# A change to a kernel

A Trainium2 kernel in raw Bass. Each change is traced through the code before it is run; then its result is given, and at the end why.

## The inputs

From the reference program:

~~~python
D_MODEL = 1024
BATCH = 1
SEQ = 512
DEPTH = 2
N_MIXERS = 2
HEAD_DIM_A = 64
DIL_GROUPS = ((128, 1), (512, 4), (2048, 16))
HEADS_PER_GROUP_A = 6
N_HEADS_A = HEADS_PER_GROUP_A * len(DIL_GROUPS)
WIDTH_A = N_HEADS_A * HEAD_DIM_A
N_BUCKETS = 32
T5_MAX_DISTANCE = 1024
N_HEADS_B = 16
QK_NOPE_DIM = 64
QK_ROPE_DIM = 32
V_HEAD_DIM = 64
Q_LORA_RANK = 256
KV_LORA_RANK = 128
WIDTH_B = N_HEADS_B * V_HEAD_DIM
IN_B = Q_LORA_RANK + KV_LORA_RANK + QK_ROPE_DIM + WIDTH_B
ROPE_THETA = 10000.0
Q_BLOCK = 128
DEPTH_A = (DEPTH + N_MIXERS - 1) // N_MIXERS
DEPTH_B = DEPTH // N_MIXERS
DEEPNORM_ALPHA = (2.0 * DEPTH) ** 0.25
DEEPNORM_BETA = (8.0 * DEPTH) ** -0.25
LN_EPS = 1e-5
RMS_EPS = 1e-6
NEG_INF = -1e30
DEPTH_2 = 4
N_MIXERS_2 = 3
N_CONV_LAYERS = (DEPTH_2 + 2) // 3
N_POOL_LAYERS = (DEPTH_2 + 1) // 3
N_ATTN_LAYERS = DEPTH_2 // 3
CONV_WIDTH = 3
POOL_WINDOWS = (2, 4, 8, 16)
N_POOL_GROUPS = len(POOL_WINDOWS)
POOL_GROUP_CH = D_MODEL // N_POOL_GROUPS
def setup_inputs(seed=0):
    out = dict(first_inputs(seed))
    for name, value in second_inputs(seed + 1).items():
        if name != "x":
            out[name + "_2"] = value
    return out
def setup_inputs(seed=0):
    import zlib
    import numpy as np
    out = dict(_drawn_inputs(seed))
    spreads = {}
    factors = {'rel_bias': 8.0,
     'ada_b': 8.0,
     'a_w_in': 3.252,
     'a_w_out': 3.664,
     'b_q_norm': 8.0,
     'b_w_uq': 6.154,
     'b_kv_norm': 8.0,
     'lambda_k1_2': 8.0}
    for name, (base, spread) in spreads.items():
        noise = np.random.default_rng([zlib.crc32(name.encode()), seed]).standard_normal(out[name].shape)
        drawn = base * np.exp(spread * noise) if base else spread * noise
        out[name] = __import__('jax').numpy.asarray(drawn.astype(out[name].dtype))
    for name, factor in factors.items():
        out[name] = (out[name] * factor).astype(out[name].dtype)
    return out
~~~

## The kernel

This version passes the check below. Parts that the changes do not touch are left out, as marked.

~~~python
import math
from contextlib import ExitStack
import numpy as np
import concourse.bass as bass
from concourse import mybir
from concourse.alu_op_type import AluOpType as ALU
ACT = mybir.ActivationFunctionType
AX = mybir.AxisListType
F32 = mybir.dt.float32
F32R = mybir.dt.float32r
P = 128
S = 512
D = 1024
KD = D // P
QB = S // P
# ... lines 16 to 22 left out
HB = 16
# ... lines 24 to 41 left out
LAST = HC - 1
# ... lines 43 to 49 left out
NJ = HPG // 2
UNITS = 2 * QB
# ... lines 52 to 105 left out
NPAIR = HB // 2
NB_BLOCKS = NPAIR * 8
# ... lines 108 to 113 left out
        self.eng, self.sem, self.base, self.n = eng, sem, 0, 0
# ... lines 115 to 136 left out
def build(nc, stream, ada_w, xT, cols, table, onehot, rope, inv_count, windows, ada_late, out):
    place = {"at": 16512}
    def sb(name, shape, dt=F32, at=None):
        size = 4 * int(np.prod(shape[1:]))
        if at is None:
            at = place["at"]
            place["at"] += -(-size // 32) * 32
        assert at + size <= 229344, (name, at + size)
        return nc.alloc_sbuf_tensor_at(name, shape, dt, offset=at)
    u_hi = sb("u_hi", [P, KD, S], F32R)
    u_lo_at = place["at"]
    u_lo = sb("u_lo", [P, KD, S], F32R)
    y = sb("y", [P, KD, S], F32, at=u_lo_at)
    w_hi = sb("w_hi", [P, RING, CW], F32R)
    w_lo = sb("w_lo", [P, RING, CW], F32R)
    arena = place["at"]
    place["at"] += ARENA
    x = sb("x", [P, KD, S])
    w_raw = sb("w_raw", [P, RING, CW])
    par = sb("par", [P, N_COLS])
    mod = sb("mod", [P, 48])
    sc = sb("sc", [P, KD])
    ident = sb("ident", [P, P])
    ones = sb("ones", [P, P])
    eps_ln = sb("eps_ln", [P, 1])
    eps_rms = sb("eps_rms", [P, 1])
    col = sb("col", [P, 32])
    sqx_at = place["at"]
    sqx = sb("sqx", [P, 2, S])
    acc = sb("acc", [P, S], at=sqx_at)
    acc2 = sb("acc2", [P, S], at=sqx_at + 4 * S)
    sq = sb("sq", [P, 2, S])
    assert place["at"] == sqx_at + 4 * S * 4
# ... lines 170 to 175 stand in the diff
            t = sb(name, shape, dt, at=at["n"])
            assert at["n"] + 4 * int(np.prod(shape[1:])) <= arena + ARENA, name
            at["n"] += -(-4 * int(np.prod(shape[1:])) // 32) * 32
            return t
        return take
    take = region()
    h_hi = take("h_hi", [P, KF, S], F32R)
    h_lo = take("h_lo", [P, KF, S], F32R)
    take = region()
    ada_ring = take("ada_ring", [P, ADA_SLOTS, KD, 2 * P])
    hot = take("hot", [P, A_BIAS_AT + BIAS_W])
    bias_sb = take("bias_sb", [P, A_BIAS_AT + BIAS_W])
    tab = take("tab", [P, NB])
    ada_acc = take("ada_acc", [P, 2, 2 * P])
    ada_base = take("ada_base", [P, 2, KD])
    take = region()
    m_hi = take("m_hi", [P, KD, S], F32R)
    m_lo = take("m_lo", [P, KD, S], F32R)
    cv = take("cv", [P, 3, S])
    inv = take("inv", [P, 4, S])
    win_raw = take("win_raw", [P, 4, WINS])
# ... lines 197 to 209 left out
    pa = sb("pa", [P, 2, 2 * S], at=sqx_at)
    take = region(KA * S * 4)
    ma_hi = take("ma_hi", [P, KA, S], F32R)
    ma_lo = sb("ma_lo", [P, KA, S], F32R, at=arena + 4 * (KA * S + 4 * NG * S + 2 * NG * S + 2 * A_COLS + 2 * A_BAND))
# ... lines 214 to 224 left out
    pb = sb("pb", [P, 4, S], at=sqx_at)
    vb = sb("vb", [P, QB, WB], at=u_lo_at)
# ... lines 227 to 242 left out
    ps = nc.alloc_psum_tensor("ps", [P, 8, S], F32)
# ... lines 244 to 247 left out
    def sem(name):
        return nc.alloc_semaphore(name)
# ... lines 250 to 313 left out
    win_landed = sem("windows_landed")
    win_ready = sem("windows_rounded")
    pool_rs = sem("pool_row_factor_ready")
    z_hi_ready = sem("pool_products_hi_ready")
    pool_out = sem("pool_windows_summed")
    q_evac = sem("q_evac")
    k_evac = sem("k_evac")
    v_evac = sem("v_evac")
    v_turned = sem("v_turned")
    v_ready = sem("v_ready")
    gate_tanh = sem("gate_tanh")
    gate_ready = sem("gate_ready")
    band_landed = [sem(f"band_landed{i}") for i in range(2)]
    band_c_landed = sem("band_c_landed")
    a_hi_ready = sem("dilated_parts_hi_ready")
    ma_hi_ready = sem("dilated_outputs_hi_ready")
    s_done = sem("scores_done")
    s_read = sem("scores_read")
    m_ready = sem("max_ready")
    e_ready = sem("exp_ready")
    p_ready = sem("probs_ready")
    t_done = sem("probs_turned")
# ... lines 336 to 341 stand in the diff
    q_read = sem("query_bank_read")
    q_hi_ready = sem("queries_hi_ready")
    mb_hi_ready = sem("latent_outputs_hi_ready")
    grp_done = sem("pair_group_done")
    rope_landed = sem("rope_landed")
    c_sq = sem("head_squares_ready")
    c_sums = sem("head_square_columns")
    c_factor = sem("head_factor_columns")
    c_spread = sem("head_factor_spread")
    c_half_out = sem("last_head_half_ready")
    c_bank_read = sem("head_projection_read")
    c_v_turned = sem("head_values_turned")
    c_v_out = sem("head_values_ready")
    rsx_made = sem("rs_x_ready")
    out_stored = sem("out_stored")
    def bank(b, n=S, p0=0, p1=P, at=0):
        return ps[p0:p1, b, at:at + n]
    def load_chunk(sp, c, slot):
        sp.dma_start(w_raw[:, slot, :], stream[c]).then_inc(landed[slot], 16)
    def split_hi(act, c0, step=0):
        slot = c0 % RING
        act.wait_ge(landed[slot], 16 * (c0 // RING + 1) + step * (16 // RING))
        if c0 >= RING:
            act.wait_ge(chunk_used, c0 - RING + 1 + step)
# ... lines 366 to 376 left out
    def group(pe, o, c0, step, tiles, before=None, done=None, start=True, stop=True):
        seen = None
        for n, (c, t, parts) in enumerate(tiles):
            if c != seen:
                if t == 0:
                    pe.wait_ge(lo_ready, c0 + c + 1 + step)
# ... lines 383 to 389 left out
            elif last or tiles[n + 1][0] != c:
# ... lines 391 to 400 left out
    def x_square_tile(t):
        return sq[:, t % 2, :] if t % 4 < 2 else tmp[:, t % 2, :]
# ... lines 403 to 412 left out
    def keep_busy(pe, b, count, width):
        for _ in range(count):
            pe.matmul(bank(b, width), ones[:, :], bass.AP(ident, 0, [[P, P], [0, width // P], [1, P]]),
# ... lines 416 to 422 left out
    def pe_spread(pe, n):
        keep_busy(pe, 5, 2, 2 * P)
        pe.wait_ge(y_factor, n.up("fin"))
        for b in range(QB):
            r = bass.AP(col, 12 + b, [[32, P], [0, P]])
            mm = pe.matmul(bank(6, P, at=b * P), r, ident[:, :], start=True, stop=True)
# ... lines 429 to 432 left out
        nc.scalar.activation(dst, bank(b), ACT.Sqrt, bias=eps[:, 0:1], scale=1.0 / width).then_inc(dev_ready, 1)
    def dve_rs(dve, ch, n, dst):
        dve.wait_ge(dev_ready, n)
        ch(nc.vector.reciprocal(dst, dst))
# ... lines 437 to 440 left out
    with nc.Block() as block:
        @block.sync
        def _(sp):
# ... lines 444 to 450 left out
            def spread_a(jp):
                for hh in range(2):
                    for g in range(NG):
                        head = HPG * g + 2 * jp + hh
                        src = bass.AP(a_bias_dram.tensor, head * A_BIAS, [[0, 32], [1, A_BIAS]])
                        sp.dma_start(a_bias_rows[head], src).then_inc(a_rows[jp], 16)
            def load_bands(jp, hh):
# ... lines 458 to 460 left out
                for b in range(QB):
                    r = slice(32 * b, 32 * b + 32)
                    for b2 in range(QB):
                        at = (2 * jp + hh) * 32 * A_BIAS + (4 * (b2 - b) + 12) * SPAN + 31
                        src = bass.AP(a_bias_rows.tensor, at, [[A_BIAS - 1, 32], [SPAN, 7], [1, 32]])
                        dst = band_a[r, hh, 0:7 * P].rearrange("p (d c) -> p d c", d=7)[:, :, 32 * b2:32 * b2 + 32]
                        sp.dma_start(dst, src).then_inc(band_landed[hh], 16)
                    for g in (1, 2):
                        at = (HPG * g + 2 * jp + hh) * 32 * A_BIAS + (15 - 4 * b) * SPAN + 31
                        src = bass.AP(a_bias_rows.tensor, at, [[A_BIAS - 1, 32], [4 * SPAN, QB], [1, 32]])
# ... lines 471 to 507 left out
        def _(pool):
            nc.gpsimd.memset(ident[:, :], 0.0).then_inc(consts_made, 1)
# ... lines 510 to 513 left out
            nc.gpsimd.affine_select(out=ident[:, :], in_=ident[:, :], compare_op=ALU.not_equal, fill=1.0,
# ... lines 515 to 524 left out
        def _(pe):
# ... lines 526 to 528 left out
            def turn(o, src):
                return pe.transpose(o, src, ident[:, :])
# ... lines 531 to 537 left out
            def spread_column(b, c0):
                for r in range(QB):
                    mm = pe.matmul(bank(b, P, at=r * P), bass.AP(col, c0 + r, [[32, P], [0, P]]), ident[:, :],
# ... lines 541 to 625 left out
            def a_project(jp, g, which):
                if jp:
                    pe.wait_ge(k_evac if which else q_evac, NG * jp + g)
                    pe.wait_ge(s_read, 2 * UNITS * jp - 2)
# ... lines 630 to 636 left out
            def a_values(jp):
# ... lines 638 to 640 left out
                pe.wait_ge(o_evac, UNITS * jp)
# ... lines 642 to 655 left out
            def a_gate(jp, g):
                if g == 1:
                    pe.wait_ge(v_ready, QB * jp + QB)
                elif g == 2:
# ... lines 660 to 670 left out
            def a_scores(i):
# ... lines 672 to 678 left out
                if i >= 2:
                    pe.wait_ge(s_read, 2 * i - 2)
# ... lines 681 to 687 left out
            def a_turn(i):
                pe.wait_ge(p_ready, i + 1)
# ... lines 690 to 695 left out
            def a_pv(i):
                b = i % QB
                pe.wait_ge(t_evac, i + 1)
                if i >= 2:
                    pe.wait_ge(o_evac, i - 1)
# ... lines 701 to 759 left out
                for k in range(KA):
                    mm = a_out_tile(m, k)
                    if (KA * m + k) % TPC == TPC - 1 and k < KA - 1:
                        mm.then_inc(chunk_used, 1)
                mm.then_inc(chunk_used if m == KD - 1 else grp_done, 1)
                if m == 2:
                    layernorm_first()
            layernorm_sums(0)
            opening(BASE["b_lat"], False)
            group(pe, bank(4), BASE["b_lat"] + 4, 0, [(0, k, u_parts(k)) for k in range(KD)])
            for g in range(NPAIR):
                if g >= 2:
                    pe.wait_ge(gate_ready, G0 + g - 1)
                group(pe, bank(5 + g % 2), BASE["b_gate"] + g, 0, [(0, k, u_parts(k)) for k in range(KD)])
                if g == 1:
                    pe_sums(pe, n.up("acc"), acc[:, :])
                    pe_sums(pe, n.up("acc"), sq[:, 0, :], 0)
            cq = [(cq_hi[:, k, :], cq_lo[:, k, :]) for k in range(2)]
            ck = (ck_hi[:, :], ck_lo[:, :])
            def b_queries(p, hh):
                if p:
                    if hh:
# ... lines 782 to 787 stand in the diff
                    o = bank(5 + hh)
                group(pe, o, b_chunk(p), 0, [(0, 2 * hh, cq[0]), (0, 2 * hh + 1, cq[1])],
                      done=None if hh else grp_done)
            def b_keys(p):
                if p:
                    pe.wait_ge(q_read, 2 * p + 1)
                group(pe, bank(7), b_chunk(p), 0, [(0, 4, ck)], done=grp_done)
            def b_scores(i):
                p, b, hh = i // 8, i % 8 // 2, i % 2
                if b == 0:
                    pe.wait_ge(q_evac, Q0 + 2 * p + hh + 1)
                    pe.wait_ge(k_evac, K0 + p + 1)
                if i >= 3:
                    pe.wait_ge(s_read, R0 + i - 2)
                q = [t[:, p % 2, hh, b * P:(b + 1) * P] for t in (qb_hi, qb_lo)]
# ... lines 803 to 809 stand in the diff
                    mm = turn(bank(i % 2, P, at=k * P), pb[:, i % 4, k * P:(k + 1) * P])
                mm.then_inc(t_done, 1)
            def b_pv(i):
                p, b = i // 8, i % 8 // 2
                pe.wait_ge(t_evac, T0 + i + 2)
                if b == 0 and p >= 2:
                    pe.wait_ge(o_evac, O0 + p - 1)
                for k in range(QB):
                    for hh in range(2):
                        r = slice(64 * hh, 64 * hh + 64)
                        mm = pe.matmul(ps[r, 2 + p % 2, b * P:(b + 1) * P],
# ... lines 821 to 826 stand in the diff
            b_queries(0, 1)
            pe.wait_ge(lo_ready, BASE["b_v"] + 1)
            for j in range(2 * QB):
                b, half = j // 2, j % 2
                if j >= 4:
                    pe.wait_ge(v_ready, V0 + j - 3)
                slot, w = BASE["b_v"] % RING, slice(half * S, (half + 1) * S)
                product(bank(j % 4), (ck_hi[:, b * P:(b + 1) * P], ck_lo[:, b * P:(b + 1) * P]),
                        (w_hi[:, slot, w], w_lo[:, slot, w]), True,
                        True).then_inc(v_turned if j < 2 * QB - 1 else chunk_used, 1)
            b_scores(0)
            b_scores(1)
            pe.wait_ge(v_ready, V0 + 2 * QB)
            for i in range(NB_BLOCKS):
# ... lines 841 to 856 stand in the diff
                    tile_ready(k)
                    for m in range(2):
                        if k == order[0]:
                            pe.wait_ge(lo_ready, base + m + 1)
                        mm = product(bank(m), chunk_tiles((base + m) % RING, k), m_parts(k), k == order[0], k == order[-1])
                        if k == order[-1]:
                            mm.then_inc(chunk_used, 1)
                for m in range(2, KD):
                    if m >= 4:
                        pe.wait_ge(out_evac, count0 + m - 3)
                    group(pe, bank(m % 4), base + m, 0, [(0, k, m_parts(k)) for k in range(KD)])
                    if m == 2 and after_third:
                        after_third()
            out8(BASE["b_out"], KD, lambda k: pe.wait_ge(m_split, KA + k + 1), after_third=layernorm_first)
            layernorm_sums(1)
            def ffn(layer):
                opening(BASE[f"up{layer}"], True)
                def column(f, at, step):
                    for j in range(2):
                        group(pe, bank(at + j), BASE[f"up{layer}"] + 2 * f + j, step,
                              [(0, k, u_parts(k)) for k in range(KD)])
                column(2, 4, 0)
# ... lines 879 to 974 left out
            def head_spread(hd):
                pe.wait_ge(c_factor, hd + 1)
                for b in range(QB):
                    r = bass.AP(col, 12 + b, [[32, P], [0, P]])
                    mm = pe.matmul(bank(7, P, at=b * P), r, ident[:, :], start=True, stop=True)
# ... lines 980 to 985 left out
            def c_values(hd, e):
# ... lines 987 to 989 left out
                elif e:
# ... lines 991 to 996 left out
            def c_turn_values(hd, e):
                pe.wait_ge(c_bank_read, 6 * hd + 5 + e)
                if hd and e:
                    pe.wait_ge(o_evac, O1 + hd)
                elif hd:
                    pe.wait_ge(t_evac, T1 + 4 * hd)
# ... lines 1003 to 1005 left out
            def c_scores(hd, b):
# ... lines 1007 to 1009 left out
                for j in range(2):
                    pe.wait_ge(s_read, R1 + 8 * hd + 2 * b + j - 1)
# ... lines 1012 to 1014 left out
            def c_turn(hd, b):
                pe.wait_ge(p_ready, P1 + 4 * hd + b + 1)
                pe.wait_ge(t_evac, T1 + 4 * hd + b)
# ... lines 1018 to 1022 left out
            def c_pv(hd, b):
                pe.wait_ge(t_evac, T1 + 4 * hd + b + 1)
                if b == 0:
                    pe.wait_ge(c_v_out, 2 * hd + 2)
                    if hd:
                        pe.wait_ge(o_evac, O1 + hd)
# ... lines 1029 to 1035 left out
            def c_out_heads(m, k0, k1):
                if k0 == 0:
                    pe.wait_ge(lo_ready, BASE["c_out"] + m + 1)
                    pe.wait_ge(o_evac, O1 + LAST)
# ... lines 1040 to 1047 left out
            for hd in range(HC):
                more = hd < LAST
# ... lines 1050 to 1063 left out
                if hd and more:
                    c_project(6 * hd + 6)
                elif not more:
# ... lines 1067 to 1070 left out
                if more:
# ... lines 1072 to 1079 left out
                if more:
                    c_project(6 * hd + 8)
                    c_project(6 * hd + 9)
                else:
                    pe.wait_ge(s_read, R1 + 8 * HC)
# ... lines 1085 to 1093 left out
            for k in range(early, KD):
                if k == early:
                    pe.wait_ge(c_half_out, 1)
                else:
                    pe.wait_ge(o_evac, O1 + HC)
# ... lines 1099 to 1112 left out
        def _(act):
# ... lines 1114 to 1126 left out
            def chunk(stage, j, step=0):
                if not (stage in begun and j == 0 and is_first(step)):
                    split_hi(act, BASE[stage] + j + RING - 1, step)
            def ada_parts():
                for t in range(KD):
# ... lines 1132 to 1134 left out
                    for dst in (u_hi[:, t, :], tmp[:, t % 2, :]):
                        nc.scalar.activation(dst, x[:, t, :], ACT.Identity, scale=mod[:, 32 + t:33 + t],
                                             bias=mod[:, 24 + t:25 + t]).then_inc(u_hi_ready, 1)
            def norm_first(layer):
                act.wait_ge(ln_first_sum, layer + 1)
                nc.scalar.activation(tmp[:, 0, :], bank(7), ACT.Copy, scale=1.0 / (2 * P)).then_inc(ln_mean0, 1)
# ... lines 1141 to 1148 left out
            def norm_out(layer, stage):
                for m in range(KD):
# ... lines 1151 to 1153 left out
                    elif m == 4:
                        for k in range(3):
                            norm_square(layer, k)
                    elif m > 4:
                        norm_square(layer, m - 2)
            def copy_bias(half):
                lo, hi = 2 * S * half, min(A_BIAS, 2 * S * (half + 1))
                act.wait_ge(bias_done, half + 1)
                nc.scalar.activation(bias_sb[0:HA, lo:hi],
                                     ps[0:HA, 4:6, :].rearrange("p a b -> p (a b)")[:, 0:hi - lo],
                                     ACT.Copy).then_inc(bias_copied, 1)
            for t in range(KD):
# ... lines 1166 to 1168 left out
                elif t == 3:
# ... lines 1170 to 1176 left out
                for dst in (u_hi[:, t, :], tmp[:, t % 2, :]):
# ... lines 1178 to 1184 left out
            nc.scalar.activation(bias_sb[0:HC, A_BIAS_AT:], ps[0:HC, 4:6, :].rearrange("p a b -> p (a b)"),
# ... lines 1186 to 1190 left out
            def load_band(dst, head):
                src = bass.AP(bias_rows.tensor, P - 1 + head * P * BIAS_W, [[BIAS_W - 1, P], [1, TOE]])
# ... lines 1193 to 1205 left out
            def late_refills(jp, step):
                for _ in range(LATE_REFILLS[jp][step]):
# ... lines 1208 to 1211 left out
            def a_tanh(jp, g):
# ... lines 1213 to 1216 left out
                nc.scalar.activation(tmp[:, 3, :], bank(A_GATE_BANKS[g]), ACT.Tanh, scale=0.5).then_inc(gate_tanh, 1)
            def a_exp(i):
                act.wait_ge(m_ready, i + 1)
                nc.scalar.activation(pa[:, i % 2, 0:A_COLS], pa[:, i % 2, 0:A_COLS], ACT.Exp,
                                     bias=col[:, 3:4], accum_out=col[:, 4 + i % 2:5 + i % 2]).then_inc(e_ready, 1)
            def a_turned(i):
# ... lines 1223 to 1225 left out
                nc.scalar.activation(pta[:, i % 2, :], ps[:, 0:2, :].rearrange("p a b -> p (a b)")[:, 0:A_COLS],
# ... lines 1227 to 1264 left out
            act.wait_ge(o_evac, UNITS * NJ)
# ... lines 1266 to 1314 left out
            act.dma_start(krope[:, :, :], rope[:, 2:4, :]).then_inc(rope_landed, 16)
            act.wait_ge(bias_stored, 16)
            for head in range(HC):
                src = bass.AP(bias_dram.tensor, head * BIAS_W, [[0, P], [1, BIAS_W]])
                act.dma_start(bias_rows[head], src).then_inc(c_rows, 16)
            for j in range(5):
                chunk("b_lat", j)
            for g in range(NPAIR):
                chunk("b_gate", g)
                act.wait_ge(chunk_used, BASE["b_gate"] + g + 1)
                if g:
                    act.wait_ge(gate_ready, G0 + g)
                nc.scalar.activation(tmp[:, 3, :], bank(5 + g % 2), ACT.Tanh, scale=0.5).then_inc(gate_tanh, 1)
                if g == 1:
                    act_dev(act, n.up("sums"), rs[:, :], QL, eps_rms)
                    act_dev(act, n.up("sums"), rs_x[:, :], KL, eps_rms, 0)
            def b_keys(p):
                act.wait_ge(grp_done, GRP0 + 2 * p + 2)
                for hh in range(2):
                    r = slice(64 * hh, 64 * hh + 64)
                    nc.scalar.activation(kb_hi[r, p % 2, hh, :], ps[r, 7, :], ACT.Copy).then_inc(k_hi_ready, 1)
            def b_query_hi(p, hh):
# ... lines 1337 to 1350 stand in the diff
            b_query_hi(0, 1)
            for j in range(2 * QB):
                b, half = j // 2, j % 2
                if j < 2 * QB - 1:
                    act.wait_ge(v_turned, VT0 + j + 1)
                else:
                    act.wait_ge(chunk_used, BASE["b_v"] + 1)
                nc.scalar.activation(vb[:, b, half * S:(half + 1) * S], bank(j % 4), ACT.Copy).then_inc(v_ready, 1)
            chunk("b_v", 0)
            b_exp(0)
            for i in range(NB_BLOCKS):
                p, step = i // 8, i % 8
                if i + 1 < NB_BLOCKS:
                    b_exp(i + 1)
                act.wait_ge(t_done, T0 + i + 1)
                if i >= 3:
                    act.wait_ge(o_done, T0 + 2 * ((i - 3) // 2) + 2)
                nc.scalar.activation(ptb[:, i % 3, :, :].rearrange("p k e -> p (k e)"), bank(i % 2),
                                     ACT.Copy).then_inc(t_evac, 1)
                if p + 1 < NPAIR:
                    if step == 0:
                        chunk("b_pair", p)
                    if step == 1:
                        b_query_hi(p + 1, 0)
                    if step == 2:
# ... lines 1376 to 1383 stand in the diff
            def out_squares(stage):
                for m in range(KD):
                    chunk(stage, m)
                    if m < KD - 1:
                        out_square(m)
                last_square(BASE[stage] + KD, (KD - 1) % 4)
            def last_square(used, b):
                act.wait_ge(chunk_used, used)
                act.wait_ge(sq_used, n["squ"] - 1)
                nc.scalar.activation(sq[:, 1, :], bank(b), ACT.Square).then_inc(y_last_sq, 1)
            def out_square(m):
                act.wait_ge(out_evac, n["out"] + m + 1)
                square_slot()
                nc.scalar.activation(sq[:, m % 2, :], y[:, m, :], ACT.Square).then_inc(sq_ready, 1)
            n["out"] = 2 * KD
            def finish(nxt, stage):
                n.up("out", KD)
                if nxt is not None:
                    begin(stage)
                act.wait_ge(y_sums, n.up("last"))
                nc.scalar.activation(col[:, 12:12 + QB], summed(7), ACT.Sqrt, bias=eps_rms[:, 0:1],
# ... lines 1405 to 1410 left out
            def ffn(layer, nxt, stage=None):
                def up(it):
                    first = is_first(it)
                    for f in range(2):
                        if not first:
                            chunk(f"up{layer}", 2 * f, 4 * it)
                        elif f == 0:
# ... lines 1418 to 1422 left out
                        nc.scalar.activation(tmp[:, f, :], tmp[:, f, :], ACT.Silu).then_inc(g_silu, 1)
# ... lines 1424 to 1455 left out
            for q in range(2 * QB):
                if q == 2 * QB - 1:
                    act.wait_ge(chunk_used, BASE["pool"] + 2)
                elif q >= QB:
# ... lines 1460 to 1479 left out
            def c_exps(hd, b):
                act.wait_ge(m_ready, M1 + 4 * hd + b + 1)
                for j in range(2):
                    nc.scalar.activation(pc[:, b % 2, j, :], pc[:, b % 2, j, :], ACT.Exp, bias=col[:, 2 + j:3 + j],
                                         accum_out=col[:, 4 + j:5 + j]).then_inc(e_ready, 1)
            def c_turned(hd, b):
                act.wait_ge(t_done, T1 + 4 * hd + b + 1)
                act.wait_ge(o_done, T1 + 4 * hd + b - 1)
                nc.scalar.activation(ptc[:, b % 2, :, :].rearrange("p k e -> p (k e)"), bank(4),
                                     ACT.Copy).then_inc(t_evac, 1)
            def c_value_rows(hd, e):
                act.wait_ge(c_v_turned, 2 * hd + e + 1)
                act.wait_ge(o_done, T1 + 4 * hd)
                nc.scalar.activation(vc[:, :, e * P:(e + 1) * P], bank((4, 7)[e]).rearrange("p (b t) -> p b t", b=QB),
                                     ACT.Copy).then_inc(c_v_out, 1)
            def c_norm(hd):
                for e in range(2):
                    act.wait_ge(o_done, T1 + 4 * hd + 4)
# ... lines 1498 to 1540 left out
        def _(dve):
# ... lines 1542 to 1562 left out
            def first_lo(t):
                dve.wait_ge(u_hi_ready, n.up("u_hi", 2))
                nc.vector.tensor_tensor(u_lo[:, t, :], tmp[:, t % 2, :], u_hi[:, t, :].bitcast(F32),
# ... lines 1566 to 1627 left out
            def more_rows(jp, step):
                for _ in range(LATE_ROWS[jp][step]):
                    late_rows(n.up("late") - 1)
            def a_gate(jp, g):
                dve.wait_ge(gate_tanh, NG * jp + g + 1)
                nc.vector.scalar_tensor_tensor(out=gga[:, g, :], in0=tmp[:, 3, :], scalar=1.0, in1=bank(A_GATE_BANKS[g]),
                                               op0=ALU.add, op1=ALU.mult).then_inc(gate_ready, 1)
            def a_maxima(i):
# ... lines 1636 to 1642 left out
                nc.vector.tensor_tensor_reduce(pa[:, i % 2, 0:S], bank(4 + i % 2), band_a[:, hh, o0:o0 + S], 1.0, -3.0e38,
                                               ALU.add, ALU.max, col[:, 0:1]).then_inc(s_read, 1)
                dve.wait_ge(s_done, 2 * i + 2)
                nc.vector.tensor_tensor_reduce(pa[:, i % 2, S:A_COLS], bank(6 + i % 2, 2 * P),
                                               band_a[:, hh, 7 * P:A_BAND], 1.0, -3.0e38,
                                               ALU.add, ALU.max, col[:, 1:2]).then_inc(s_read, 1)
                dve.wait_ge(s_read, 2 * i + 2)
# ... lines 1650 to 1652 left out
            def a_probs(i):
                dve.wait_ge(e_ready, i + 1)
                ch(nc.vector.reciprocal(col[:, 8 + i % 2:9 + i % 2], col[:, 4 + i % 2:5 + i % 2]))
                nc.vector.tensor_scalar(pa[:, i % 2, 0:A_COLS], pa[:, i % 2, 0:A_COLS], col[:, 8 + i % 2:9 + i % 2], None,
                                        ALU.mult).then_inc(p_ready, 1)
            def a_outputs(i):
# ... lines 1659 to 1663 left out
                nc.vector.scalar_tensor_tensor(out=ya[r, NG * jp:NG * jp + NG, at],
                                               in0=ps[r, 2 + i % 2, 0:NG * P].rearrange("p (g q) -> p g q", g=NG),
                                               scalar=0.5, in1=gga[r, :, at], op0=ALU.mult, op1=ALU.mult).then_inc(o_evac, 1)
# ... lines 1667 to 1706 left out
            def residual_less_mean(m):
                ch(nc.vector.scalar_tensor_tensor(out=x[:, m, :], in0=x[:, m, :], scalar=ALPHA, in1=tmp[:, 0, :],
                                                  op0=ALU.mult, op1=ALU.subtract))
            def less_first_mean(m):
                nc.vector.tensor_tensor(x[:, m, :], x[:, m, :], tmp[:, 0, :], ALU.subtract).then_inc(x_done, 1)
# ... lines 1712 to 1718 left out
            def residual(m, layer, b):
# ... lines 1720 to 1725 left out
                elif m == 1:
                    nc.vector.tensor_tensor(acc[:, :], x[:, 0, :], x[:, 1, :], ALU.add).then_inc(acc_ready, 1)
                    residual_scaled(2)
                elif m == 2:
# ... lines 1730 to 1736 left out
                elif m == 3:
# ... lines 1738 to 1741 left out
                elif m < KD - 1:
# ... lines 1743 to 1751 left out
            def layernorm(layer, nxt_scaled):
# ... lines 1753 to 1761 left out
                nc.vector.reciprocal(c, c).then_inc(ln_factor, 1)
# ... lines 1763 to 1766 left out
                for t in range(KD):
                    g0, b0 = COLS["ln_g"] + 8 * layer + t, COLS["ln_b"] + 8 * layer + t
                    v = x[:, t, :] if nxt_scaled is None else tmp[:, 2 + t % 2, :]
# ... lines 1770 to 1807 left out
            def next_parts(nxt, t):
# ... lines 1809 to 1815 left out
                elif added and t == 6:
                    add_x_square(2)
                elif added and t == KD:
# ... lines 1819 to 1822 left out
            for m in range(KD):
                if m == 0:
                    dve.wait_ge(chunk_used, BASE["a_out"] + 2)
                elif m < KD - 1:
# ... lines 1827 to 1835 left out
            ch(nc.vector.tensor_tensor(tmp[:, 0, :], lat[:, 0, :], lat[:, 0, :], ALU.mult))
            ch(nc.vector.tensor_tensor(tmp[:, 1, :], lat[:, 1, :], lat[:, 1, :], ALU.mult))
            nc.vector.tensor_tensor(acc[:, :], tmp[:, 0, :], tmp[:, 1, :], ALU.add).then_inc(acc_ready, 1)
            nc.vector.tensor_tensor(sq[:, 0, :], lat[:, 2, :], lat[:, 2, :], ALU.mult).then_inc(acc_ready, 1)
            def b_gate(g):
                dve.wait_ge(gate_tanh, VE0 + g + 1)
                nc.vector.scalar_tensor_tensor(out=ggb[:, g, :], in0=tmp[:, 3, :], scalar=1.0, in1=bank(5 + g % 2),
                                               op0=ALU.add, op1=ALU.mult).then_inc(gate_ready, 1)
            def normed(hi, lo, src, g0, factor, at):
                for dst in (tmp[:, at, :], hi):
                    ch(nc.vector.scalar_tensor_tensor(out=dst, in0=src, scalar=par[:, g0:g0 + 1], in1=factor,
                                                      op0=ALU.mult, op1=ALU.mult))
                ch(nc.vector.tensor_tensor(lo, tmp[:, at, :], hi.bitcast(F32), ALU.subtract))
# ... lines 1849 to 1865 left out
                normed(cq_hi[:, j, :], cq_lo[:, j, :], lat[:, j, :], COLS["q_norm"] + j, rs[:, :], j)
            b_gate(3)
            dve_rs(dve, ch, n.up("dev"), rs_x[:, :])
            b_gate(4)
            normed(ck_hi[:, :], ck_lo[:, :], lat[:, 2, :], COLS["kv_norm"], rs_x[:, :], 0)
            nc.vector.memset(col[:, 30:31], 0.0).then_inc(lat_evac, 1)
            for g in range(5, NPAIR):
                b_gate(g)
            def b_query_read(p, hh):
                nc.vector.tensor_tensor(tmp[:, hh, :], bank(7 if p else 5 + hh), qrope[:, hh, :],
                                        ALU.mult).then_inc(q_read, 1)
            def b_query_lo(p, hh):
                dve.wait_ge(q_hi_ready, 2 * p + hh + 1)
                nc.vector.tensor_tensor(qb_lo[:, p % 2, hh, :], tmp[:, hh, :], qb_hi[:, p % 2, hh, :].bitcast(F32),
                                        ALU.subtract).then_inc(q_evac, 1)
            def b_key_lo(p, hh):
                dve.wait_ge(k_hi_ready, 2 * p + hh + 1)
                r = slice(64 * hh, 64 * hh + 64)
                ins = nc.vector.tensor_tensor(kb_lo[r, p % 2, hh, :], ps[r, 7, :], kb_hi[r, p % 2, hh, :].bitcast(F32),
                                              ALU.subtract)
                ins.then_inc(k_evac, 1) if hh else ch(ins)
            def b_output(p):
# ... lines 1888 to 1893 stand in the diff
                                        ALU.subtract).then_inc(m_split, 1)
            def b_max(i):
                dve.wait_ge(s_done, R0 + i + 1)
                nc.vector.tensor_reduce(col[:, i % 2:i % 2 + 1], bank(4 + i % 3), AX.X, ALU.max,
                                        negate=True).then_inc(m_ready, 1)
            for hh in range(2):
                if hh == 0:
                    dve.wait_ge(grp_done, GRP0 + 1)
                else:
                    dve.wait_ge(chunk_used, b_chunk(0) + 1)
                b_query_read(0, hh)
                b_query_lo(0, hh)
                if hh == 0:
                    b_key_lo(0, 0)
                    b_key_lo(0, 1)
            b_max(0)
            for i in range(NB_BLOCKS):
# ... lines 1911 to 1926 stand in the diff
                elif step == 4 and p:
                    b_output(p - 1)
                elif step == 5 and more:
                    dve.wait_ge(chunk_used, b_chunk(p + 1) + 1)
                    b_query_read(p + 1, 1)
# ... lines 1932 to 1939 stand in the diff
                dve.wait_ge(chunk_used, BASE["b_out"] + m + 1)
                residual(m, 1, m % 4)
            layernorm(1, (0, 0, True))
            def finish(layer, which, nxt):
                f = n.up("fin")
                c = col[:, 12:12 + QB]
                dve.wait_ge(dev_ready, n.up("dev"))
                nc.vector.reciprocal(c, c).then_inc(y_factor, 1)
                dve.wait_ge(y_spread, f)
                factor = bank(6)
                def scaled_y(t):
                    g0 = norm_col(layer, which, t)
                    ch.later(nc.vector.scalar_tensor_tensor(out=tmp[:, 2 + t % 2, :], in0=y[:, t, :],
                                                            scalar=par[:, g0:g0 + 1], in1=factor, op0=ALU.mult,
                                                            op1=ALU.mult))
                scaled_y(0)
                for t in range(KD):
                    ch.sync()
                    nc.vector.tensor_tensor(x[:, t, :], x[:, t, :], tmp[:, 2 + t % 2, :], ALU.add).then_inc(x_done, 1)
                    if t + 1 < KD:
                        scaled_y(t + 1)
# ... lines 1961 to 1972 left out
            def ffn(layer, nxt):
                rs_of_x()
                def column(fi, at, f, step):
                    c1 = BASE[f"up{layer}"] + 2 * fi + 2 * step
                    dve.wait_ge(chunk_used, c1 + 1)
                    nc.vector.tensor_tensor(tmp[:, f, :], bank(at), rs_x[:, :], ALU.mult).then_inc(g_scaled, 1)
                    dve.wait_ge(chunk_used, c1 + 2)
                    ch(nc.vector.tensor_tensor(tmp[:, 2 + f, :], bank(at + 1), rs_x[:, :], ALU.mult))
                    dve.wait_ge(g_silu, layer * KF + fi + 1 + step)
                    ch(nc.vector.tensor_tensor(tmp[:, 2 + f, :], tmp[:, 2 + f, :], tmp[:, f, :], ALU.mult))
                    parts(h_hi[:, fi + step, :], h_lo[:, fi + step, :], tmp[:, 2 + f, :], h_done)
# ... lines 1984 to 1998 left out
            def conv(which, layer, nxt):
                rs_of_x()
                def in_body(it):
                    for c in range(4):
# ... lines 2003 to 2011 left out
                        ch(nc.vector.tensor_scalar(cv[:, 2, :], cv[:, 1, :], par[:, bass.ds(w0 + 8, 1)], None, ALU.mult))
                        ch(nc.vector.scalar_tensor_tensor(out=cv[:, 2, 1:S], in0=cv[:, 1, 0:S - 1],
                                                          scalar=par[:, bass.ds(w0, 1)], in1=cv[:, 2, 1:S],
                                                          op0=ALU.mult, op1=ALU.add))
                        ch(nc.vector.scalar_tensor_tensor(out=cv[:, 2, 0:S - 1], in0=cv[:, 1, 1:S],
                                                          scalar=par[:, bass.ds(w0 + 16, 1)], in1=cv[:, 2, 0:S - 1],
# ... lines 2018 to 2031 left out
            nc.vector.reciprocal(col[:, 24:24 + QB], col[:, 24:24 + QB]).then_inc(pool_rs, 1)
# ... lines 2033 to 2050 left out
            def c_queries(hd, j):
# ... lines 2052 to 2054 left out
                ch(nc.vector.scalar_tensor_tensor(out=tmp[:, j, :], in0=bank(b), scalar=DC ** -0.5,
# ... lines 2056 to 2059 left out
                ins = nc.vector.tensor_tensor(qc_lo[:, hd % 2, j, :], tmp[:, j, :],
                                              qc_hi[:, hd % 2, j, :].bitcast(F32), ALU.subtract)
                ins.then_inc(q_evac, 1) if j else ch(ins)
            def c_keys(hd, j):
# ... lines 2064 to 2066 left out
                ch(nc.vector.tensor_tensor(tmp[:, 2 + j, :], bank(b), rs_x[:, :], ALU.mult))
# ... lines 2068 to 2070 left out
                ins = nc.vector.tensor_tensor(kc_lo[:, hd % 2, j, :], tmp[:, 2 + j, :],
# ... lines 2072 to 2080 left out
            def c_maxima(hd, b):
                if b == 0:
                    dve.wait_ge(band_c_landed, 16 * (hd + 1))
                for j in range(2):
                    dve.wait_ge(s_done, R1 + 8 * hd + 2 * b + j + 1)
                    dve.wait_ge(t_done, T1 + 4 * hd + b - 1)
                    o0 = (QB - 1 - b) * P
                    nc.vector.tensor_tensor_reduce(pc[:, b % 2, j, :], bank(5 + j), band_c[:, hd % 2, o0:o0 + S], 1.0,
                                                   -3.0e38, ALU.add, ALU.max, col[:, j:j + 1]).then_inc(s_read, 1)
                dve.wait_ge(s_read, R1 + 8 * hd + 2 * b + 2)
                nc.vector.tensor_scalar(col[:, 2:4], col[:, 0:2], -1.0, None, ALU.mult).then_inc(m_ready, 1)
            def c_probs(hd, b):
                dve.wait_ge(e_ready, E1 + 8 * hd + 2 * b + 2)
                ch(nc.vector.reciprocal(col[:, 8:10], col[:, 4:6]))
                ch(nc.vector.tensor_tensor(col[:, 10:11], col[:, 9:10], col[:, 20:21], ALU.mult))
                ch(nc.vector.tensor_scalar(pc[:, b % 2, 0, :], pc[:, b % 2, 0, :], col[:, 8:9], None, ALU.mult))
                nc.vector.scalar_tensor_tensor(out=pc[:, b % 2, 0, :], in0=pc[:, b % 2, 1, :],
                                               scalar=col[:, 10:11], in1=pc[:, b % 2, 0, :], op0=ALU.mult,
                                               op1=ALU.add).then_inc(p_ready, 1)
            def c_factors(hd):
                dve.wait_ge(dev_ready, n.up("dev"))
                nc.vector.reciprocal(col[:, 12:12 + QB], col[:, 12:12 + QB]).then_inc(c_factor, 1)
            def c_gained(hd):
                for e in range(2):
                    dve.wait_ge(c_sq, 2 * hd + e + 1)
                    ch.later(nc.vector.tensor_scalar(tmp[:, e, :], bank(2 + e), col[:, 22 + e:23 + e], None, ALU.mult))
            def c_outputs(hd):
                ch.sync()
                dve.wait_ge(c_spread, hd + 1)
                for e in range(2):
                    k = 2 * hd + e
                    for dst in (m_hi[:, k, :], tmp[:, e, :]):
                        ch(nc.vector.tensor_tensor(dst, tmp[:, e, :], bank(7), ALU.mult))
                    ins = nc.vector.tensor_tensor(m_lo[:, k, :], tmp[:, e, :], m_hi[:, k, :].bitcast(F32),
                                                  ALU.subtract)
                    if e:
                        ins.then_inc(o_evac, 1)
                    elif hd == LAST:
# ... lines 2119 to 2127 left out
            for hd in range(HC):
                more = hd < LAST
# ... lines 2130 to 2133 left out
                if hd:
                    dve.wait_ge(o_done, T1 + QB * hd)
# ... lines 2136 to 2144 left out
                if more:
                    c_queries(hd + 1, 0)
                c_probs(hd, 2)
                c_maxima(hd, 3)
                if more:
                    c_queries(hd + 1, 1)
                c_probs(hd, 3)
                if more:
                    c_keys(hd + 1, 0)
                    c_keys(hd + 1, 1)
            c_gained(LAST)
            c_factors(LAST)
            c_outputs(LAST)
            ch(nc.vector.memset(acc[:, :], 0.0))
            for m in range(KD):
                dve.wait_ge(chunk_used, BASE["c_out"] + m + 1)
                evac_y(m, C_OUT_BANKS[m])
            finish(2, 1, (2, 2, True))
            ffn(2, (3, 0, True))
            conv(1, 3, (3, 2, True))
            ffn(3, None)
T0 = O0 = M0 = P0 = UNITS * NJ
# ... lines 2167 to 2173 stand in the diff
ACC1 = 11
X_DONE_BEFORE_LAST = 0
OUT_BEFORE_CONV = {0: 2 * KD, 1: 8 * KD}
OUT_BEFORE_FFN = {0: 3 * KD, 1: 5 * KD, 2: 7 * KD, 3: 9 * KD}
OUT_BEFORE_POOL = 4 * KD
SQ_BEFORE_POOL = 2 * (KD + KD - 1)
SQX_WITH_POOL = KD
OUT_BEFORE_C = 6 * KD
X_DONE_BEFORE_LAST = KD * (1 + 2 + 7)
def _tiles(w, order):
    return [w[k * P:(k + 1) * P, m * P:(m + 1) * P] for k, m in order]
def _pack(tiles, per_chunk=TPC):
    n = -(-len(tiles) // per_chunk)
    out = np.zeros((n, P, TPC, P), np.float32)
    for i, t in enumerate(tiles):
        out[i // per_chunk, :, i % per_chunk, :] = t
    return out.reshape(n, P, CW)
def _by_columns(w, columns):
    return _tiles(w, [(k, m) for m in columns for k in range(w.shape[0] // P)])
def _buckets(delta, furthest):
    n = np.abs(delta)
# ... lines 2195 to 2235 left out
def kernel(**inputs):
# ... lines 2237 to 2261 left out
    chunks.append(_pack(_by_columns(gate, range(NPAIR))))
    def pair_tiles(pair):
        tiles = []
        for hh in range(2):
# ... lines 2266 to 2274 left out
    for pair in range(1, NPAIR):
# ... lines 2276 to 2305 left out
    col = lambda v: np.asarray(v).reshape(-1, P)
# ... lines 2307 to 2326 left out
~~~

## The check

Each version is built for the chip and then run in the instruction-level simulator with its race detector on. The run must end, and the outputs must be finite and agree with the reference within bounds. A version can fail by a data race, a semaphore race, a deadlock, NaN or inf, wrong values, a read of memory that it has not written, or a refusal by the build. The simulator fills memory that was never written with NaN and refuses most reads of bytes that still belong to an earlier tile.

## Change 1, to the kernel above

~~~diff
--- before.py
+++ after.py
@@ -170,6 +170,7 @@
     rs = sb("rs", [P, S])
     rs_x = sb("rs_x", [P, S])
     tmp = sb("tmp", [P, 4, S])
+    den = sb("den", [P, 3, 8])
     def region(start=0):
         at = {"n": arena + start}
         def take(name, shape, dt=F32):
@@ -336,6 +337,9 @@
     t_evac = sem("probs_turned_evac")
     o_done = sem("pv_done")
     o_evac = sem("pv_evac")
+    den_inv = sem("pair_denominators_inverted")
+    den_spread = sem("pair_denominators_spread")
+    o_normed = sem("pair_outputs_normed")
     m_split = sem("mixer_out_split")
     lat_evac = sem("lat_evac")
     k_hi_ready = sem("keys_hi_ready")
@@ -782,6 +786,8 @@
                         pe.wait_ge(k_evac, K0 + p + 1)
                     else:
                         pe.wait_ge(q_read, 2 * p)
+                        if p >= 2:
+                            pe.wait_ge(o_normed, p - 1)
                     o = bank(7)
                 else:
                     pe.wait_ge(gate_ready, G0 + NPAIR - 1 + hh)
@@ -803,7 +809,7 @@
                 k = [t[:, p % 2, hh, :] for t in (kb_hi, kb_lo)]
                 product(bank(4 + i % 3), q, k, True, True).then_inc(s_done, 1)
             def b_turn(i):
-                pe.wait_ge(p_ready, P0 + i + 1)
+                pe.wait_ge(s_read, R0 + i + 1)
                 if i >= 2:
                     pe.wait_ge(t_evac, T0 + i - 1)
                 for k in range(QB):
@@ -821,6 +827,17 @@
                                        vb[:, k, p * P + 64 * hh:p * P + 64 * hh + 64], ptb[:, (i + hh) % 3, k, :],
                                        start=k == 0, stop=k == QB - 1)
                 mm.then_inc(o_done, 2)
+            def b_spread(p):
+                pe.wait_ge(den_inv, p + 1)
+                pe.wait_ge(q_read, 2 * min(p + 2, NPAIR))
+                if p == NPAIR - 1:
+                    pe.wait_ge(o_normed, p)
+                for b in range(QB):
+                    for hh in range(2):
+                        mm = pe.matmul(ps[64 * hh:64 * hh + 64, 7, b * P:(b + 1) * P],
+                                       bass.AP(den, 8 * (p % 3) + QB * hh + b, [[24, P], [0, 64]]), ident[:, :],
+                                       start=True, stop=True)
+                mm.then_inc(den_spread, 1)
             pe.wait_ge(lat_evac, 1)
             b_queries(0, 0)
             b_keys(0)
@@ -841,16 +858,19 @@
                 p, step = i // 8, i % 8
                 if i + 2 < NB_BLOCKS:
                     b_scores(i + 2)
+                if p + 1 < NPAIR and step == 2:
+                    b_keys(p + 1)
+                b_turn(i)
+                if i and i % 2 == 0:
+                    b_pv(i - 2)
                 if p + 1 < NPAIR:
                     if step == 0:
                         b_queries(p + 1, 0)
-                    if step == 2:
-                        b_keys(p + 1)
-                b_turn(i)
-                if i and i % 2 == 0:
-                    b_pv(i - 2)
-                if p + 1 < NPAIR and step == 4:
-                    b_queries(p + 1, 1)
+                    if step == 4:
+                        b_queries(p + 1, 1)
+                if p and step == 6:
+                    b_spread(p - 1)
+            b_spread(NPAIR - 1)
             b_pv(NB_BLOCKS - 2)
             def out8(base, count0, tile_ready, order=tuple(range(KD)), after_third=None):
                 for k in order:
@@ -1337,14 +1357,15 @@
                 act.wait_ge(q_read, 2 * p + hh + 1)
                 nc.scalar.activation(qb_hi[:, p % 2, hh, :], tmp[:, hh, :], ACT.Copy).then_inc(q_hi_ready, 1)
             def b_output_hi(p):
-                act.wait_ge(o_evac, O0 + p + 1)
+                act.wait_ge(o_normed, p + 1)
                 nc.scalar.activation(m_hi[:, p, :], tmp[:, 2 + p % 2, :], ACT.Copy).then_inc(mb_hi_ready, 1)
             def b_exp(i):
                 act.wait_ge(m_ready, M0 + i + 1)
                 if i >= 4:
                     act.wait_ge(t_done, T0 + i - 3)
+                at = QB * (i % 2) + i % 8 // 2
                 nc.scalar.activation(pb[:, i % 4, :], bank(4 + i % 3), ACT.Exp, bias=col[:, i % 2:i % 2 + 1],
-                                     accum_out=col[:, 4 + i % 2:5 + i % 2]).then_inc(s_read, 1)
+                                     accum_out=den[:, i // 8 % 3, at:at + 1]).then_inc(s_read, 1)
             chunk("b_first", 0)
             b_query_hi(0, 0)
             b_keys(0)
@@ -1376,8 +1397,9 @@
                         b_keys(p + 1)
                     if step == 5:
                         b_query_hi(p + 1, 1)
-                if p and step == 6:
-                    b_output_hi(p - 1)
+                if p >= 2 and step == 0:
+                    b_output_hi(p - 2)
+            b_output_hi(NPAIR - 2)
             b_output_hi(NPAIR - 1)
             norm_out(1, "b_out")
             layernorm_parts(1, "conv_in0", False, (0, 0))
@@ -1888,6 +1910,14 @@
                 dve.wait_ge(o_done, T0 + 8 * p + 8)
                 nc.vector.scalar_tensor_tensor(out=tmp[:, 2 + p % 2, :], in0=bank(2 + p % 2), scalar=0.5,
                                                in1=ggb[:, p, :], op0=ALU.mult, op1=ALU.mult).then_inc(o_evac, 1)
+            def b_denominators(p):
+                dve.wait_ge(s_read, R0 + 8 * p + 8)
+                nc.vector.reciprocal(den[:, p % 3, :], den[:, p % 3, :]).then_inc(den_inv, 1)
+            def b_normed(p):
+                dve.wait_ge(o_evac, O0 + p + 1)
+                dve.wait_ge(den_spread, p + 1)
+                nc.vector.tensor_tensor(tmp[:, 2 + p % 2, :], tmp[:, 2 + p % 2, :], bank(7),
+                                        ALU.mult).then_inc(o_normed, 1)
             def b_output_lo(p):
                 dve.wait_ge(mb_hi_ready, p + 1)
                 nc.vector.tensor_tensor(m_lo[:, p, :], tmp[:, 2 + p % 2, :], m_hi[:, p, :].bitcast(F32),
@@ -1911,16 +1941,19 @@
                 p, step = i // 8, i % 8
                 more = p + 1 < NPAIR
                 if i + 1 < NB_BLOCKS:
+                    if i:
+                        dve.wait_ge(s_read, R0 + i)
                     b_max(i + 1)
-                dve.wait_ge(s_read, R0 + i + 1)
-                ch(nc.vector.reciprocal(col[:, 8 + i % 2:9 + i % 2], col[:, 4 + i % 2:5 + i % 2]))
-                nc.vector.tensor_scalar(pb[:, i % 4, :], pb[:, i % 4, :], col[:, 8 + i % 2:9 + i % 2], None,
-                                        ALU.mult).then_inc(p_ready, 1)
+                if step == 0 and p:
+                    b_denominators(p - 1)
                 if step == 1 and more:
                     dve.wait_ge(grp_done, GRP0 + 2 * (p + 1) + 1)
                     b_query_read(p + 1, 0)
-                elif step == 2 and more:
-                    b_query_lo(p + 1, 0)
+                elif step == 2:
+                    if more:
+                        b_query_lo(p + 1, 0)
+                    if p >= 2:
+                        b_output_lo(p - 2)
                 elif step == 3 and more:
                     b_key_lo(p + 1, 0)
                     b_key_lo(p + 1, 1)
@@ -1932,8 +1965,11 @@
                 elif step == 6 and more:
                     b_query_lo(p + 1, 1)
                 if step == 7 and p:
-                    b_output_lo(p - 1)
+                    b_normed(p - 1)
+            b_denominators(NPAIR - 1)
+            b_output_lo(NPAIR - 2)
             b_output(NPAIR - 1)
+            b_normed(NPAIR - 1)
             b_output_lo(NPAIR - 1)
             residual_scaled(0)
             for m in range(KD):
@@ -2167,7 +2203,7 @@
 R0 = 2 * UNITS * NJ
 Q0 = K0 = VE0 = G0 = 9
 V0, VT0 = QB * NJ, (QB - 1) * NJ
-T1, O1, R1, P1, M1 = T0 + 64, O0 + 8, R0 + 64, P0 + 64, M0 + 64
+T1, O1, R1, P1, M1 = T0 + 64, O0 + 8, R0 + 64, P0, M0 + 64
 E1 = UNITS * NJ
 Q1, K1 = 9 + 16, 9 + 8
 V1 = V0 + 8
~~~

### Trace

1. The hunks, in order.
   - SBUF: `den` [P, 3, 8] F32, 96 bytes per partition, is added after `tmp`.
   - Semaphores: `den_inv`, `den_spread` and `o_normed` are added.
   - `b_queries`: for hh = 0 and p >= 2 it adds a wait on `o_normed`, before writing bank 7.
   - `b_turn` waits on `s_read` instead of `p_ready`.
   - `b_spread` is new: it turns `den` columns into bank 7.
   - PE loop: `b_keys`, `b_turn` and `b_pv` now precede `b_queries`; `b_spread(p - 1)` comes at step 6 and a last one follows the loop.
   - ACT: `b_output_hi` waits on `o_normed`; `b_exp` accumulates into `den`; `b_output_hi(p - 2)` moves to step 0.
   - DVE: `b_denominators` and `b_normed` are added; per-block normalisation is removed; `b_output_lo` moves to step 2, with a new tail.
   - Constants: `P1` becomes `P0`.

2. Operands of the new instructions. `bass.AP(den, 8 * (p % 3) + QB * hh + b, [[24, P], [0, 64]])` has a row of 3*8 = 24 elements and repeats one column 64 times as the stationary operand. Against `ident` it gives out[m, n] = den[n], on partitions 64*hh to 64*hh + 63 and columns of block b. That is the layout `b_output` uses, with queries along the free axis and a head in each half. `b_normed` reads one PSUM tensor and one SBUF tensor, and the Trainium skill's PSUM page permits at most one PSUM tensor input for VectorE. These forms are legal, and 96 bytes is small growth.

3. Who writes `den` before its first read? `b_exp(i)` writes column `QB * (i % 2) + i % 8 // 2` of row `i // 8 % 3`. For i = 0 to 7 the columns are 0, 4, 1, 5, 2, 6, 3, 7, so all eight are filled. `b_denominators(p)` waits `s_read` >= R0 + 8p + 8, meaning all eight exps. Reuse of a row by pair p + 3 waits on `t_done` from turns that the PE issues after `b_spread(p)`. The buffer closes.

4. Removed waits. The DVE used to wait `s_read` >= R0 + i + 1 in every iteration. Now `dve.wait_ge(s_read, R0 + i)` precedes `b_max(i + 1)`, which overwrites `col[:, (i + 1) % 2]`. Exp i - 1 is the last reader of that column and its increment is R0 + i. `b_turn(i)` waits R0 + i + 1, which is exp i itself. `p_ready` gets no increments in this stage, and `P1 = P0` agrees with that.

5. `tmp[:, 2 + p % 2, :]`. `b_output(q)` writes at DVE loop q + 1 step 4, `b_normed(q)` rewrites at step 7, ACT copies at loop q + 2 step 0, and `b_output_lo(q)` reads at loop q + 2 step 2. `b_output(q + 2)` comes at loop q + 3 step 4. The slot is free by then.

6. Bank 7 and the new wait in `b_queries`. The lines are `if p >= 2: pe.wait_ge(o_normed, p - 1)`, with p the argument. The PE loop calls `b_queries(p + 1, 0)` at step 0, so loop trips by hand are as follows.
   - Loop 0: `b_queries(1, 0)`, p = 1, no new wait; `q_read` >= 2 is met by the two reads before the loop.
   - Loop 1, i = 8: `b_queries(2, 0)` waits `q_read` >= 4 and then `o_normed` >= 1.

   Question: who brings `o_normed` to 1 by then?

7. The only increment of `o_normed` is in `b_normed`. The DVE calls it under `if step == 7 and p: b_normed(p - 1)`, and once after the loop. Its first call is `b_normed(0)` in loop 1, step 7 (i = 15). That call waits `o_evac` >= O0 + 1 and `den_spread` >= 1.

   `den_spread` is incremented only at the end of `b_spread`. Its first call is `b_spread(0)`, under `if p and step == 6` in PE loop 1, i = 14. That lies behind the PE's wait at i = 8, in the same instruction stream.

   So the PE at i = 8 waits for `o_normed` >= 1, the DVE's increment needs `den_spread` >= 1, and that needs the PE to reach i = 14. The cycle is closed.

8. Could the PE get past? The Trainium skill's TensorE page lets only LDWEIGHTS be pulled ahead of matmuls; matmuls stay in program order, and the spread matmuls are behind a semaphore wait in program order as well. Nor can the DVE reach i = 15 by itself: before that `b_max(11)` needs scores of block 11, which the PE issues at i = 9. At i = 8 the PE has issued `b_scores(10)`, `b_turn(8)` and `b_pv(6)`, and then it stops. Neither schedule nor timing can raise the count.

9. Is the offset excused by a base? `o_normed` is a new semaphore, and the ACT waits `o_normed` >= p + 1 for pair p, so it counts from zero with one per pair. The count available at PE loop 1 step 0 is 0, against the 1 wanted. A middle trip has the same shape: loop 4 calls `b_queries(5, 0)` and wants 4, while `b_normed(3)` needs `b_spread(3)` at loop 4 step 6.

10. The other bank 7 wait, `pe.wait_ge(q_read, 2 * min(p + 2, NPAIR))`. `b_spread(0)` in loop 1 wants 4. But `b_queries(2, 1)`, issued at step 4 of that loop, is read by `b_query_read(2, 1)`, increment 6, at DVE step 5. `b_turn(14)` waits on exp 14, which follows `b_max(14)`; that comes at the top of DVE iteration 13, ahead of the read in that iteration. So nothing would order the spread's write after that read, and it would be a bank 7 race. The PE never gets there, since it stops at i = 8.

11. Weighing. The race in step 10 lies behind the stop in step 7, which is certain on every schedule and met first, in the second pair's first block. The remaining places close. The forecast is a deadlock among PE and DVE, with ACT starved behind them.

Verdict before the run: it deadlocks (chance of passing: 2 in 100).

### Result

The version deadlocked.

~~~text
DeadlockException: Deadlock detected!
simulate(): machine quiescent with 8 timeline(s) still parked — deadlock:
  Core 0: PE waits for DVE, DVE waits for PE.
  The program has branches, so an instruction said to be still to come may never run.
  Core 0: PE is stuck at I-3116 (EventSemaphore, just before kernel.py:374): pair_outputs_normed (Sem209) is 0 and must be >= 1. DVE I-15546 (TensorTensor, kernel.py:1919) would add 1, but comes 21 instructions after I-15512, where DVE is stuck; 7 more instructions would add to it.
  Core 0: DVE is stuck at I-15512 (TensorTensor, kernel.py:1897): pair_group_done (Sem216) is 10 and must be >= 11. PE I-3122 (Matmult, kernel.py:376) would add 1, but comes 6 instructions after I-3116, where PE is stuck; 11 more instructions would add to it.
  Core 0: ACT is stuck at I-12631 (EventSemaphore, just before kernel.py:1389): probs_turned (Sem203) is 33 and must be >= 34. PE I-3132 (Matmult, kernel.py:534) would add 1, but comes 14 instructions after I-3116, where PE is stuck; 70 more instructions would add to it.
  Core 0: PL is stuck at I-475 (TensorTensor, kernel.py:524): chunk_hi_ready (Sem104) is 68 and must be >= 69. ACT I-12684 (Activation, kernel.py:370) would add 1, but comes 35 instructions after I-12631, where ACT is stuck; 239 more instructions would add to it.
  Core 0: SP is stuck at I-18221 (FusedRegOps, just before kernel.py:364): chunk_lo_ready (Sem105) is 68 and must be >= 69. PL I-476 (TensorT
~~~

## Trying a fix

Step 7 found this: `pair_outputs_normed` 0 against 1. At that place only `p - 2` outputs can be normed, so the count drops by one. Step 10's short `q_read` count is repaired too: pair p + 2's second read makes 2 * (p + 3).

~~~diff
--- before.py
+++ after.py
@@ -787,6 +787,6 @@
                     else:
                         pe.wait_ge(q_read, 2 * p)
-                        if p >= 2:
-                            pe.wait_ge(o_normed, p - 1)
+                        if p >= 3:
+                            pe.wait_ge(o_normed, p - 2)
                     o = bank(7)
                 else:
@@ -830,5 +830,5 @@
             def b_spread(p):
                 pe.wait_ge(den_inv, p + 1)
-                pe.wait_ge(q_read, 2 * min(p + 2, NPAIR))
+                pe.wait_ge(q_read, 2 * min(p + 3, NPAIR))
                 if p == NPAIR - 1:
                     pe.wait_ge(o_normed, p)
~~~

`b_queries(3, 0)` wants one normed output, supplied by `b_normed(0)` one loop earlier, so the cycle opens. `b_spread(0)` wants six query reads; the sixth comes at DVE step 5 and needs the PE only up to step 4. The last spread is capped at 2 * NPAIR. Remaining risk lies in unprinted lines and in places that the stop at block 8 kept hidden, such as the delayed outputs; the printed counts close. Chance of passing: 87 in 100.

The patched version passed the check.

The run confirms that the build and simulator accept both hunks together; the patched version was not run on a chip. The patch cures the deadlock and keeps the deferred normalisation, the shared bank 7 and both waits. It adds no order that bank 7 does not need. The `q_read` hunk was not tested alone, so the pass does not prove that the old count raced.

## Why change 1 failed

The code decides the rule: an engine must not wait for a count whose increment depends on its own later instructions. Before the change, bank 7 held no spreads, and `q_read` and `k_evac` covered its reuse by queries and keys; on the PE's side their increments depend only on instructions that it issued earlier.

The cycle follows from program order and semaphores, so a chip would hang too. The Trainium skill's TensorE page keeps matmuls in program order, so nothing overtakes the wait.

For the second place, which no run showed failing, the rule is that a write to a shared bank waits for the last read of what the bank held, not for an earlier read of the same series.

The trace in hindsight. The forecast was right. Step 7 decided it, and step 9 confirmed the counts: 0 available against 1 wanted. Step 8's `b_max(11)` would indeed block the DVE, but the message shows it stopping earlier, at i = 9, on the query group that the PE holds back. That count, `pair_group_done` 10 against 11, comes from the message; step 7 found only the wait on `o_normed` and its cycle.

Step 10's bank 7 race was never reached. By the code it remains likely, and the patched version removes it by counting the sixth read. Neither the deadlock nor the pass settles whether the old count would have been reported as a race.

To carry over. When a new wait guards reuse of a shared PSUM bank in a software-pipelined loop, find the loop trip in which its count is produced and check that the production does not depend on instructions behind the wait on the same engine.
